# A change to a kernel

A Trainium2 kernel in Tile for eight cores. Each change is traced through the code before it is run; then its result is given, and at the end why.

## The inputs

From the reference program:

~~~python
D_MODEL = 1024
BATCH = 1
SEQ = 256
DEPTH = 2
N_MIXERS = 2
CONV_WIDTH = D_MODEL
CONV_K = 3
N_HEADS = 16
HEAD_DIM = D_MODEL // N_HEADS
ATTN_WIDTH = N_HEADS * HEAD_DIM
MOBA_BLOCK = 256
MOBA_TOPK = 3
Q_CHUNK = 64
N_CONV_LAYERS = (DEPTH + 1) // 2
N_ATTN_LAYERS = DEPTH // 2
EPS = 1e-6
NEG = -1e30
kernel_name = "hybrid_shortconv_moba_gated"
_drawn_inputs = setup_float32
def setup_float32(seed: int = 0) -> dict:
    key = jax.random.key(0)
    ks = jax.random.split(key, 10)
    f32 = jnp.float32
    x = jax.random.normal(ks[0], (BATCH, SEQ, D_MODEL), f32)
    norm_g = 1.0 + 0.02 * jax.random.normal(ks[1], (DEPTH, D_MODEL), f32)
    conv_w_in = jax.random.normal(ks[2], (N_CONV_LAYERS, D_MODEL, 4 * CONV_WIDTH), f32) * D_MODEL ** -0.5
    conv_w = jax.random.normal(ks[3], (N_CONV_LAYERS, CONV_K, CONV_WIDTH), f32) * CONV_K ** -0.5
    conv_w_out = jax.random.normal(ks[4], (N_CONV_LAYERS, CONV_WIDTH, D_MODEL), f32) * CONV_WIDTH ** -0.5
    attn_w_in = jax.random.normal(ks[5], (N_ATTN_LAYERS, D_MODEL, 4 * ATTN_WIDTH), f32) * D_MODEL ** -0.5
    q_norm_g = 1.0 + 0.02 * jax.random.normal(ks[6], (N_ATTN_LAYERS, HEAD_DIM), f32)
    k_norm_g = 1.0 + 0.02 * jax.random.normal(ks[7], (N_ATTN_LAYERS, HEAD_DIM), f32)
    attn_w_out = jax.random.normal(ks[8], (N_ATTN_LAYERS, ATTN_WIDTH, D_MODEL), f32) * ATTN_WIDTH ** -0.5
    return {"x": x, "norm_g": norm_g, "conv_w_in": conv_w_in, "conv_w": conv_w,
            "conv_w_out": conv_w_out, "attn_w_in": attn_w_in, "q_norm_g": q_norm_g,
            "k_norm_g": k_norm_g, "attn_w_out": attn_w_out}
def setup_float32(seed=0):
    import zlib
    import numpy as np
    out = dict(_drawn_inputs(seed))
    spreads = {}
    factors = {'q_norm_g': 8.0, 'k_norm_g': 8.0}
    for name, (base, spread) in spreads.items():
        noise = np.random.default_rng([zlib.crc32(name.encode()), seed]).standard_normal(out[name].shape)
        drawn = base * np.exp(spread * noise) if base else spread * noise
        out[name] = __import__('jax').numpy.asarray(drawn.astype(out[name].dtype))
    for name, factor in factors.items():
        out[name] = (out[name] * factor).astype(out[name].dtype)
    return out
def setup_inputs():
    return {k: jnp.asarray(v).astype(jnp.bfloat16) for k, v in setup_float32(0).items()}
~~~

## The kernel

This version passes the check below.

~~~python
import ml_dtypes
import numpy as np
import concourse.bass as bass
from concourse import mybir
BF = mybir.dt.bfloat16
F16 = mybir.dt.float16
F32 = mybir.dt.float32
AF = mybir.ActivationFunctionType
OP = mybir.AluOpType
AX = mybir.AxisListType.X
SYNC = mybir.DependencyInfo(mybir.DependencyClass.Sync, mybir.DependencyReason.DATA)
EPS = 1e-6
NEG = -1e30
GROUPS = [list(range(8))]
COLS = ("core_a", "core_b", "hbm")
CK = 1536
def input_shard_spec():
    return {
        "conv_w": (None, None, COLS),
        "conv_w_out": (None, None, COLS),
        "attn_w_out": (None, None, COLS),
    }
def _split3(a):
    a = np.asarray(a, np.float64)
    parts = []
    for _ in range(3):
        p = a.astype(ml_dtypes.bfloat16)
        parts.append(p.astype(np.float64))
        a = a - parts[-1]
    return np.stack(parts)
def _alibi_rows():
    slopes = 2.0 ** (-8.0 * np.arange(1, 17) / 16)
    out = np.zeros((8, 6, CK))
    pos = np.arange(256)
    for r in range(8):
        c = out[r]
        c[0:3, 0:256], c[3:6, 0:256] = pos, 1.0
        c[0:3, 768:1024], c[3:6, 768:1024] = 1.0, pos
        for h in range(2):
            s = float(np.float32(slopes[2 * r + h]))
            for t in range(2):
                o = 256 + t * 256 + h * 128
                c[0:3, o:o + 128] = _split3(np.full(128, s))
                c[3:6, o:o + 128] = _split3(-s * pos[t * 128:t * 128 + 128])
            o = 1024 + h * 256
            c[0:3, o:o + 256] = _split3(s * pos)
            c[3:6, o:o + 256] = _split3(np.full(256, -s))
    return out.reshape(48, CK).astype(ml_dtypes.bfloat16)
def kernel(tc, ins, outs):
    nc = tc.nc
    x, out = ins["x"][0], outs[0][0]
    alibi_d = nc.inline_tensor(_alibi_rows(), name="alibi_rows")
    T = [slice(0, 128), slice(128, 256)]
    with (
        tc.sbuf_pool(name="const", bufs=1) as cp,
        tc.sbuf_pool(name="work", bufs=1) as wp,
        tc.psum_pool(name="ps", bufs=1) as pp,
    ):
        def ps(bank, shape, dtype=F32, name="ps"):
            return pp.tile(shape, dtype, name=name, tag=f"bank{bank}")
        xt = [wp.tile([128, 1024], BF, name=f"xt{i}") for i in range(2)]
        xo = wp.tile([128, 2, 128], BF, name="xo")
        wc = [wp.tile([128, 8, 128], BF, name=f"wc{j}") for j in range(4)]
        wa = [wp.tile([128, 8, 128], BF, name=f"wa{j}") for j in range(4)]
        wco = wp.tile([128, 8, 128], BF, name="wco")
        wao = wp.tile([128, 8, 128], BF, name="wao")
        ck = cp.tile([128, CK], BF, name="ck")
        gst = cp.tile([16, 128], BF, name="gst")
        row_in = cp.tile([3, 128], BF, name="row_in")
        gn_in = cp.tile([2, 128], BF, name="gn_in")
        g1bf = cp.tile([128, 1], BF, name="g1bf")
        y_all = [wp.tile([128, 8, 128], BF, name=f"y_all{t}") for t in range(2)]
        h_all = [wp.tile([128, 8, 128], BF, name=f"h_all{t}") for t in range(2)]
        o_all = [wp.tile([128, 8, 128], BF, name=f"o_all{t}") for t in range(2)]
        fin = [wp.tile([128, 8, 128], BF, name=f"fin{t}") for t in range(2)]
        ss_all = wp.tile([128, 8, 2], F32, name="ss_all")
        nc.scalar.preload_act_table_set("natural_log_exp_and_others")
        with (
            tc.collective(replica_groups=GROUPS, sems=10,
                          shared_outs=[t[:] for t in y_all + h_all + o_all + fin] + [ss_all[:]]) as cc,
            tc.manual_schedule(),
        ):
            sem_i = iter(cc.sems)
            def gather(dst, src, pat="R p f -> S p R f", **sizes):
                s = next(sem_i)
                dst = dst if isinstance(dst, bass.AP) else dst[:]
                inc = cc.remote_dma_broadcast_einops(dst, src, remote_sem=s, repeat=pat, **({"sizes": sizes} if sizes else {}))
                return cc.wait_inc(s, inc, acquire=[dst])
            def spread(dst, src):
                return gather(dst, src, "R (q k) f -> S (R q) k f", k=8)
            def mm(o, l, r, start=False, stop=False):
                return nc.tensor.matmul(o, lhsT=l, rhs=r, start=start, stop=stop, skip_group_check=True)
            def tt(o, a, b, op=OP.mult):
                return nc.vector.tensor_tensor(out=o, in0=a, in1=b, op=op)
            def ts(o, a, s1, s2=None, op0=OP.mult, op1=None):
                kw = {} if op1 is None else {"op1": op1}
                return nc.vector.tensor_scalar(out=o, in0=a, scalar1=s1, scalar2=s2, op0=op0, **kw)
            def act(o, i, f, **kw):
                return nc.scalar.activation(out=o, in_=i, func=f, **kw)
            wz = cp.tile([128, 512], BF, name="wz")
            nc.vector.memset(wz[:], 0.0)
            nc.vector.memset(ck[:], 0.0)
            nc.sync.dma_start(out=xt[0][:], in_=x[T[0], :])
            nc.scalar.dma_start(out=gst[:], in_=ins["norm_g"].rearrange("l (k c) -> (l k) c", c=128))
            nc.scalar.dma_start(out=xt[1][:], in_=x[T[1], :])
            nc.scalar.dma_start(out=row_in[0:3, :], in_=ins["conv_w"][0])
            pid = nc.sync.partition_id()
            w_in = ins["conv_w_in"][0].rearrange("(k p) (j n) -> p k j n", p=128, j=4)
            a_in = ins["attn_w_in"][0].rearrange("(k p) (j n) -> p k j n", p=128, j=4)
            KH = [slice(0, 4), slice(4, 8)]
            def load(dst, src, j, after=(None, None)):
                for h, a in zip(KH, after):
                    d = nc.sync.dma_start(out=dst[:, h], in_=src[:, h, j, bass.ds(pid * 128, 128)])
                    if a is not None:
                        tc.add_manual_dep(d.ins, a.ins.name, SYNC)
                return d
            for j in (3, 1, 2, 0):
                load(wc[j], w_in, j)
            nc.sync.dma_start(out=g1bf[:], in_=ins["norm_g"][1, bass.ds(pid * 128, 128)].rearrange("(p o) -> p o", o=1))
            nc.sync.dma_start(out=wco[:], in_=ins["conv_w_out"][0].rearrange("(p k) c -> p k c", k=8))
            nc.sync.dma_start(out=ck[0:6, :], in_=alibi_d[bass.ds(pid * 6, 6), :])
            load(wa[0], a_in, 0)
            wa1_dma = load(wa[1], a_in, 1)
            ident = cp.tile([128, 128], BF, name="ident")
            nident = cp.tile([128, 128], BF, name="nident")
            ident32 = cp.tile([128, 128], F32, name="ident32")
            for tile_, val in ((ident, 1.0), (nident, -1.0)):
                nc.gpsimd.memset(tile_[:], 0.0)
                nc.gpsimd.affine_select(out=tile_[:], in_=tile_[:], compare_op=OP.not_equal, fill=val,
                                        base=0, pattern=[[-1, 128]], channel_multiplier=1)
            for i, n in enumerate(("q_norm_g", "k_norm_g")):
                nc.gpsimd.dma_start(out=gn_in[i:i + 1, :].rearrange("o (h c) -> o h c", h=2),
                                    in_=ins[n][:, :].unsqueeze(1).broadcast_to([1, 2, 64]))
            mask_s = cp.tile([128, 128], BF, name="mask_s")
            mask_t = cp.tile([128, 128], BF, name="mask_t")
            for m, c in ((mask_s, 1), (mask_t, -1)):
                nc.gpsimd.memset(m[:], 0.0)
                nc.gpsimd.affine_select(out=m[:], in_=m[:], compare_op=OP.is_ge, fill=NEG,
                                        base=0, pattern=[[-c, 128]], channel_multiplier=c)
            pid_p = nc.gpsimd.partition_id()
            for t in range(2):
                nc.gpsimd.tensor_copy(out=xo[:, t], in_=xt[t][:, bass.ds(pid_p * 128, 128)])
            ones_h = cp.tile([128, 128], BF, name="ones_h")
            nc.vector.memset(ones_h[:], 0.0)
            nc.vector.memset(ones_h[0:64, 0:64], 1.0 / 64)
            nc.vector.memset(ones_h[64:128, 64:128], 1.0 / 64)
            ones_c = cp.tile([128, 1], BF, name="ones_c")
            nc.vector.memset(ones_c[:], 1.0)
            eps_t = cp.tile([128, 1], F32, name="eps_t")
            nc.vector.memset(eps_t[:], EPS)
            c44 = cp.tile([128, 1], F32, name="c44")
            nc.vector.memset(c44[:], 44.0)
            up = wp.tile([128, 258], BF, name="up")
            nc.vector.memset(up[:, 0:2], 0.0)
            v = [wp.tile([128, 2, 65], BF, name=f"v{t}") for t in range(2)]
            for t in range(2):
                nc.vector.memset(v[t][:, :, 64:65], 1.0)
            nc.vector.tensor_copy(out=ident32[:], in_=ident[:])
            def warm_up(n):
                o = ps(7, [128, 512], name="warm")
                for _ in range(n):
                    nc.tensor.matmul(o[:], lhsT=wz[:, 0:128], rhs=wz[:], start=True, stop=True)
            warm_up(5)
            ssq = wp.tile([128, 2], F32, name="ssq")
            junk = wp.tile([128, 1024], BF, name="junk")
            xT = wp.tile([128, 8, 256], BF, name="xT")
            g2x = cp.tile([128, 8, 2], BF, name="g2x")
            rowc = wp.tile([128, 256], F32, name="rowc")
            srow = wp.tile([128, 256], F32, name="srow")
            s2row = wp.tile([128, 256], F32, name="s2row")
            XH = [slice(0, 512), slice(512, 1024)]
            KQ = [range(4), range(4, 8)]
            for t in range(2):
                act(junk[:], xt[t][:], AF.Square, accum_out=ssq[:, t:t + 1])
            pst = ps(0, [128, 16], BF, name="pst")
            nc.tensor.transpose(pst[:], gst[:], ident[0:16, 0:16])
            nc.vector.tensor_copy(out=g2x[:], in_=pst[:, 0:8].unsqueeze(2).broadcast_to([128, 8, 2]))
            pt = [[ps(1 + 2 * tb + h, [128, 4, 128], BF, name=f"pt{tb}{h}") for h in range(2)] for tb in range(2)]
            def transpose_x(tb, h):
                for k in range(4):
                    nc.tensor.transpose(pt[tb][h][:, k], xt[tb][:, XH[h]][:, k * 128:k * 128 + 128], ident[:])
            def evac_x(tb, h):
                k = slice(4 * h, 4 * h + 4)
                tt(xT[:, k, T[tb]].rearrange("p k (a b) -> p k a b", b=2),
                   pt[tb][h][:].rearrange("p k (a b) -> p k a b", b=2),
                   g2x[:, k].unsqueeze(2).broadcast_to([128, 4, 64, 2]))
            def proj(o, j, t, kh, first=True):
                for k in KQ[kh]:
                    mm(o, wc[j][:, k], xT[:, k, T[t]], start=(first and k == 0), stop=(k == 7))
            for t in range(2):
                for h in range(2):
                    transpose_x(t, h)
                    evac_x(t, h)
            pz, pc = [ps(b, [128, 256], name=f"pj{j}") for b, j in ((5, 3), (6, 1))]
            for t in range(2):
                proj(pz[:, T[t]], 3, t, 0, first=(t == 0))
            psc = ps(0, [128, 4], BF, name="psc")
            nc.tensor.transpose(psc[:, 0:3], row_in[:], ident[0:3, 0:3])
            taps = cp.tile([128, 3, 128], BF, name="taps")
            rows = cp.tile([128, 4], F32, name="rows")
            gn = cp.tile([128, 2], F32, name="gn")
            nc.vector.tensor_copy(out=rows[:, 0:3], in_=psc[:, 0:3])
            for i in range(3):
                ts(taps[:, i], ident[:], rows[:, i:i + 1])
            psr = ps(7, [128, 256], name="psr")
            for t in range(2):
                mm(psr[:, T[t]], ssq[:, t:t + 1].broadcast_to([128, 128]), ident32[:], start=(t == 0), stop=True)
            for t in range(2):
                proj(pz[:, T[t]], 3, t, 1)
            act(rowc[:], psr[:], AF.Ln, scale=1.0 / 1024, bias=eps_t[:])
            act(srow[:], rowc[:], AF.Exp, scale=-0.5)
            act(s2row[:], rowc[:], AF.Exp, scale=-1.0)
            for kh in range(2):
                for t in range(2):
                    proj(pc[:, T[t]], 1, t, kh, first=(t == 0))
            pv = [ps(1 + t, [128, 128], name=f"pv{t}") for t in range(2)]
            for kh in range(2):
                for t in range(2):
                    proj(pv[t][:], 2, t, kh)
            gqk = cp.tile([128, 1], F32, name="gqk")
            g1own = cp.tile([128, 1], F32, name="g1own")
            cs = wp.tile([128, 256], F32, name="cs")
            zs = wp.tile([128, 256], F32, name="zs")
            sg = wp.tile([128, 256], F32, name="sg")
            a0 = wp.tile([128, 256], F32, name="a0")
            y = [wp.tile([128, 128], BF, name=f"y{t}") for t in range(2)]
            tt(zs[:], srow[:], pz[:])
            act(sg[:], zs[:], AF.Relu, bias=c44[:])
            act(sg[:], sg[:], AF.Exp, scale=-1.0, bias=c44[:])
            act(sg[:], sg[:], AF.Ln, bias=1.0)
            act(sg[:], sg[:], AF.Exp, scale=-1.0)
            tt(zs[:], zs[:], srow[:])
            tt(cs[:], s2row[:], pc[:])
            def conv(t):
                pcv[t] = ps(6 - t, [128, 128], name=f"pcv{t}")
                for i in range(3):
                    mm(pcv[t][:], taps[:, i], up[:, 128 * t + i:128 * t + i + 128], start=(i == 0), stop=(i == 2))
            def finish_y(t):
                op = tt(y[t][:], a0[:, T[t]], pb[t][:])
                spread(y_all[t], y[t][:])
                return op
            pb = [ps(3 + t, [128, 128], name=f"pb{t}") for t in range(2)]
            pcv = [None, None]
            for t in range(2):
                tt(up[:, 2 + 128 * t:130 + 128 * t], cs[:, T[t]], pv[t][:])
                conv(t)
            tt(zs[:], zs[:], sg[:])
            for t in range(2):
                proj(pb[t][:], 0, t, 0)
            for t in range(2):
                proj(pb[t][:], 0, t, 1)
            for t in range(2):
                tt(a0[:, T[t]], zs[:, T[t]], pcv[t][:])
            finish_y(0)
            y_done = finish_y(1)
            nc.vector.tensor_copy(out=g1own[:], in_=g1bf[:])
            psg = ps(0, [128, 4], BF, name="psg")
            nc.tensor.transpose(psg[:, 0:2], gn_in[:], ident[0:2, 0:2])
            nc.vector.tensor_copy(out=gn[:], in_=psg[:, 0:2])
            ts(gqk[:], gn[:, 0:1], gn[:, 1:2], 0.125, op1=OP.mult)
            tc.add_manual_dep(wa1_dma.ins, y_done.ins.name, SYNC)
            hT = [wp.tile([128, 128], BF, name=f"hT{t}") for t in range(2)]
            sq1 = [wp.tile([128, 128], BF, name=f"sq1{t}") for t in range(2)]
            ssp = wp.tile([128, 2], F32, name="ssp")
            ph = [ps(1 + t, [128, 128], name=f"ph{t}") for t in range(2)]
            pss = ps(5, [128, 2], name="pss")
            sc0 = [ps(3 + h, [128, 4, 128], name=f"sc0{h}") for h in range(2)]
            rhs_t = ck[:, 256:768].rearrange("p (t h q) -> p t h q", t=2, h=2)
            rhs_s = ck[:, 1024:1536].rearrange("p (h k) -> p h k", h=2)
            for t in range(2):
                mm(ph[t][:], xo[:, t], ident[:], start=True)
            for h in range(2):
                mm(sc0[h][:, 0], ck[:, 768:896], rhs_s[:, h, 0:128], start=True)
                mm(sc0[h][:, 0], ident[:], mask_s[:])
                mm(sc0[h][:, 1], ck[:, 0:128], rhs_t[:, 0, h])
                mm(sc0[h][:, 1], ident[:], mask_t[:])
            warm_up(2)
            for t in range(2):
                for k in range(8):
                    mm(ph[t][:], wco[:, k], y_all[t][:, k], stop=(k == 7))
                h_done = ts(hT[t][:], ph[t][:], g1own[:])
                gather(h_all[t], hT[t][:])
                act(sq1[t][:], ph[t][:], AF.Square)
            mm(pss[:, 0:1], sq1[0][:], ones_c[:], start=True, stop=True)
            sc1 = [ps(6 * h, [128, 4, 128], name=f"sc1{h}") for h in range(2)]
            def prefill1(h):
                mm(sc1[h][:, 0:2], ck[:, 896:1024], rhs_s[:, h], start=True)
                mm(sc1[h][:, 1], ident[:], mask_s[:])
                mm(sc1[h][:, 2], ck[:, 0:128], rhs_t[:, 1, h])
                mm(sc1[h][:, 3], ck[:, 128:256], rhs_t[:, 1, h])
                mm(sc1[h][:, 3], ident[:], mask_t[:])
            prefill1(0)
            ss_mm = mm(pss[:, 1:2], sq1[1][:], ones_c[:], start=True, stop=True)
            prefill1(1)
            ss_done = nc.vector.tensor_copy(out=ssp[:], in_=pss[:])
            gather(ss_all, ssp[:])
            load(wa[3], a_in, 3, (h_done, ss_mm))
            load(wa[2], a_in, 2, (ss_done, ss_done))
            d = nc.sync.dma_start(out=wao[:], in_=ins["attn_w_out"][0].rearrange("(p k) c -> p k c", k=8))
            tc.add_manual_dep(d.ins, ss_done.ins.name, SYNC)
            qk = [ps(1 + t, [128, 4, 128], name=f"qk{t}") for t in range(2)]
            zv = [ps(5 + 2 * t, [128, 2, 128], name=f"zv{t}") for t in range(2)]
            for t in range(2):
                for j in range(2):
                    for k in range(8):
                        mm(qk[t][:, j], wa[j][:, k], h_all[t][:, k], start=(j == 0 and k == 0), stop=(k == 7))
            msc = wp.tile([128, 2], F32, name="msc")
            mse = wp.tile([128, 2], BF, name="mse")
            scol = wp.tile([128, 2], F32, name="scol")
            nc.vector.tensor_reduce(out=msc[:], in_=ss_all[:].rearrange("p r t -> p t r"), axis=AX, op=OP.add)
            ts(msc[:], msc[:], 1.0 / 1024, EPS, op1=OP.add)
            ts(mse[:], msc[:], EPS)
            s2 = [wp.tile([128, 2, 128], BF, name=f"s2{t}") for t in range(2)]
            r = [wp.tile([128, 2, 128], F32, name=f"r{t}") for t in range(2)]
            qn = [wp.tile([128, 128], F16, name=f"qn{t}") for t in range(2)]
            kn = wp.tile([128, 256], F16, name="kn")
            z2 = wp.tile([128, 2, 128], F32, name="z2")
            g2 = wp.tile([128, 2, 128], F32, name="g2")
            HS = [slice(0, 64), slice(64, 128)]
            def qk_norm(t):
                nc.vector.scalar_tensor_tensor(out=qn[t][:], in0=qk[t][:, 0], scalar=gqk[:], in1=r[t][:, 0], op0=OP.mult, op1=OP.mult)
                tt(kn[:, T[t]], qk[t][:, 1], r[t][:, 1])
            def proj2(o, t, j, first):
                for k in range(8):
                    mm(o, h_all[t][:, k], wa[j][:, k], start=(first and k == 0), stop=(k == 7))
            for t in range(2):
                act(s2[t][:], qk[t][:, 0:2], AF.Square)
                if t == 0:
                    act(scol[:], msc[:], AF.Ln)
                    act(scol[:], scol[:], AF.Exp, scale=-0.5)
                mm(qk[t][:, 2:4], mse[:, t:t + 1].broadcast_to([128, 128]), ident[:].unsqueeze(1).broadcast_to([128, 2, 128]))
                mm(qk[t][:, 2:4], ones_h[:], s2[t][:], stop=True)
            for t in range(2):
                act(r[t][:], qk[t][:, 2:4], AF.Ln)
                act(r[t][:], r[t][:], AF.Exp, scale=-0.5)
            for t in range(2):
                proj2(zv[t][:, 0], t, 3, True)
                qk_norm(t)
            for t in range(2):
                act(z2[:, t], zv[t][:, 0], AF.Relu, scale=scol[:, t:t + 1], bias=c44[:])
            mx = [[wp.tile([128, 1], BF, name=f"mx{t}{h}") for h in range(2)] for t in range(2)]
            sc = [sc0, sc1]
            pT = [[wp.tile([128, t + 1, 128], BF, name=f"pT{t}{h}") for h in range(2)] for t in range(2)]
            rinv = [[wp.tile([128, 1], F32, name=f"rinv{t}{h}") for h in range(2)] for t in range(2)]
            y2 = [wp.tile([128, 128], BF, name=f"y2{t}") for t in range(2)]
            y2T = [wp.tile([128, 128], BF, name=f"y2T{t}") for t in range(2)]
            def scores(t):
                for h in range(2):
                    mm(sc[t][h][:, 0:t + 1], qn[t][HS[h]], kn[HS[h], 0:128 * (t + 1)], stop=True)
                    for kb in range(t + 1):
                        mm(sc[t][h][:, t + 1 + kb], kn[HS[h], T[kb]], qn[t][HS[h]])
            def sub_max(t, h):
                nc.vector.tensor_reduce(out=mx[t][h][:], in_=sc[t][h][:, 0:t + 1].rearrange("p a b -> p (a b)"), axis=AX, op=OP.max)
                mm(sc[t][h][:, t + 1:2 * t + 2], mx[t][h][:].broadcast_to([128, 128]),
                   nident[:].unsqueeze(1).broadcast_to([128, t + 1, 128]), stop=True)
            def exps(t, h):
                act(pT[t][h][:], sc[t][h][:, t + 1:2 * t + 2], AF.Exp)
            def weigh(t, h):
                for kb in range(t + 1):
                    mm(sc[t][h][:, 0, 0:65], pT[t][h][:, kb], v[kb][:, h], start=(kb == 0), stop=(kb == t))
            def gate2(t):
                for h in range(2):
                    nc.vector.reciprocal(out=rinv[t][h][:], in_=sc[t][h][:, 0, 64:65])
                for h in range(2):
                    nc.vector.scalar_tensor_tensor(out=y2[t][:, HS[h]], in0=sc[t][h][:, 0, 0:64], scalar=rinv[t][h][:],
                                                   in1=g2[:, t, HS[h]], op0=OP.mult, op1=OP.mult)
            def send_y2(t):
                yT = ps(3 + t, [128, 128], BF, name=f"yT{t}")
                nc.tensor.transpose(yT[:], y2[t][:], ident[:])
                nc.scalar.copy(out=y2T[t][:], in_=yT[:])
                spread(o_all[t], y2T[t][:])
            def pre_out(t):
                mm(pf[t][:], ident[:], xo[:, t], start=True)
                for k in range(8):
                    mm(pf[t][:], y_all[t][:, k], wco[:, k])
            HD = "p (h d) -> p h d"
            scores(0)
            proj2(zv[0][:, 1], 0, 2, False)
            scores(1)
            act(z2[:], z2[:], AF.Exp, scale=-1.0, bias=c44[:])
            act(v[0][:, :, 0:64], zv[0][:, 1].rearrange(HD, h=2), AF.Copy, scale=scol[:, 0:1])
            act(z2[:], z2[:], AF.Ln, bias=1.0)
            sub_max(0, 0)
            sub_max(0, 1)
            proj2(zv[1][:, 1], 1, 2, False)
            sub_max(1, 0)
            sub_max(1, 1)
            exps(0, 0)
            exps(0, 1)
            act(z2[:], z2[:], AF.Exp, scale=-1.0)
            exps(1, 0)
            exps(1, 1)
            def gate_z(t):
                nc.vector.scalar_tensor_tensor(out=g2[:, t], in0=zv[t][:, 0], scalar=scol[:, t:t + 1], in1=z2[:, t], op0=OP.mult, op1=OP.mult)
            pf = [ps(1 + t, [128, 128], name=f"pf{t}") for t in range(2)]
            ts(v[1][:, :, 0:64], zv[1][:, 1].rearrange(HD, h=2), scol[:, 1:2])
            for t in range(2):
                for h in range(2):
                    weigh(t, h)
            for t in range(2):
                gate_z(t)
                gate2(t)
                send_y2(t)
            pre_out(0)
            pre_out(1)
            fo = [wp.tile([128, 128], BF, name=f"fo{t}") for t in range(2)]
            def store(t, p, eng):
                gather(fin[t][p], fo[t][p])
                eng.dma_start(out=out[128 * t + p.start:128 * t + p.stop, :], in_=fin[t][p].rearrange("p r c -> p (r c)"))
            for t in range(2):
                for k in range(8):
                    mm(pf[t][:], o_all[t][:, k], wao[:, k], stop=(k == 7))
                nc.vector.tensor_copy(out=fo[t][:], in_=pf[t][:])
                for p, eng in ([(slice(0, 128), nc.sync)], [(slice(0, 64), nc.scalar), (slice(64, 128), nc.sync)])[t]:
                    store(t, p, eng)
~~~

## The check

Each version is built for the chip and then run in the instruction-level simulator with its race detector on. The run must end, and the outputs must be finite and agree with the reference within bounds. A version can fail by a data race, a semaphore race, a deadlock, NaN or inf, wrong values, a read of memory that it has not written, or a refusal by the build. The simulator fills memory that was never written with NaN and refuses most reads of bytes that still belong to an earlier tile. Tile gives a tile its slot at its first write; tiles of one tag take their slots in the order in which the code first writes them, while other ready work may be reordered; a deadlock over slots is found when the kernel is built.

## Change 1, to the kernel above

~~~diff
--- before.py
+++ after.py
@@ -109,11 +109,13 @@
             a_in = ins["attn_w_in"][0].rearrange("(k p) (j n) -> p k j n", p=128, j=4)
             KH = [slice(0, 4), slice(4, 8)]
             def load(dst, src, j, after=(None, None)):
+                ds = []
                 for h, a in zip(KH, after):
                     d = nc.sync.dma_start(out=dst[:, h], in_=src[:, h, j, bass.ds(pid * 128, 128)])
                     if a is not None:
                         tc.add_manual_dep(d.ins, a.ins.name, SYNC)
-                return d
+                    ds.append(d)
+                return ds
             for j in (3, 1, 2, 0):
                 load(wc[j], w_in, j)
             nc.sync.dma_start(out=g1bf[:], in_=ins["norm_g"][1, bass.ds(pid * 128, 128)].rearrange("(p o) -> p o", o=1))
@@ -192,21 +194,19 @@
                     transpose_x(t, h)
                     evac_x(t, h)
             pz, pc = [ps(b, [128, 256], name=f"pj{j}") for b, j in ((5, 3), (6, 1))]
-            for t in range(2):
+            psr = ps(7, [128, 256], name="psr")
+            def row_sums(t):
+                mm(psr[:, T[t]], ssq[:, t:t + 1].broadcast_to([128, 128]), ident32[:], start=(t == 0), stop=True)
+            for t in range(2):
+                row_sums(t)
                 proj(pz[:, T[t]], 3, t, 0, first=(t == 0))
+            for t in range(2):
+                proj(pz[:, T[t]], 3, t, 1)
             psc = ps(0, [128, 4], BF, name="psc")
             nc.tensor.transpose(psc[:, 0:3], row_in[:], ident[0:3, 0:3])
             taps = cp.tile([128, 3, 128], BF, name="taps")
             rows = cp.tile([128, 4], F32, name="rows")
             gn = cp.tile([128, 2], F32, name="gn")
-            nc.vector.tensor_copy(out=rows[:, 0:3], in_=psc[:, 0:3])
-            for i in range(3):
-                ts(taps[:, i], ident[:], rows[:, i:i + 1])
-            psr = ps(7, [128, 256], name="psr")
-            for t in range(2):
-                mm(psr[:, T[t]], ssq[:, t:t + 1].broadcast_to([128, 128]), ident32[:], start=(t == 0), stop=True)
-            for t in range(2):
-                proj(pz[:, T[t]], 3, t, 1)
             act(rowc[:], psr[:], AF.Ln, scale=1.0 / 1024, bias=eps_t[:])
             act(srow[:], rowc[:], AF.Exp, scale=-0.5)
             act(s2row[:], rowc[:], AF.Exp, scale=-1.0)
@@ -221,15 +221,21 @@
             g1own = cp.tile([128, 1], F32, name="g1own")
             cs = wp.tile([128, 256], F32, name="cs")
             zs = wp.tile([128, 256], F32, name="zs")
+            zr = wp.tile([128, 256], F32, name="zr")
             sg = wp.tile([128, 256], F32, name="sg")
+            gz = wp.tile([128, 256], F32, name="gz")
             a0 = wp.tile([128, 256], F32, name="a0")
             y = [wp.tile([128, 128], BF, name=f"y{t}") for t in range(2)]
+            def sigmoid(o, e):
+                nc.gpsimd.tensor_scalar(out=o, in0=e, scalar1=1.0, scalar2=-1.0, op0=OP.add, op1=OP.pow)
+            nc.vector.tensor_copy(out=rows[:, 0:3], in_=psc[:, 0:3])
+            for i in range(3):
+                ts(taps[:, i], ident[:], rows[:, i:i + 1])
             tt(zs[:], srow[:], pz[:])
-            act(sg[:], zs[:], AF.Relu, bias=c44[:])
-            act(sg[:], sg[:], AF.Exp, scale=-1.0, bias=c44[:])
-            act(sg[:], sg[:], AF.Ln, bias=1.0)
-            act(sg[:], sg[:], AF.Exp, scale=-1.0)
-            tt(zs[:], zs[:], srow[:])
+            act(sg[:], zs[:], AF.Exp, scale=-1.0)
+            for t in range(2):
+                sigmoid(sg[:, T[t]], sg[:, T[t]])
+            tt(zr[:], zs[:], srow[:])
             tt(cs[:], s2row[:], pc[:])
             def conv(t):
                 pcv[t] = ps(6 - t, [128, 128], name=f"pcv{t}")
@@ -241,24 +247,24 @@
                 return op
             pb = [ps(3 + t, [128, 128], name=f"pb{t}") for t in range(2)]
             pcv = [None, None]
+            tt(gz[:, T[0]], zr[:, T[0]], sg[:, T[0]])
             for t in range(2):
                 tt(up[:, 2 + 128 * t:130 + 128 * t], cs[:, T[t]], pv[t][:])
+                proj(pb[t][:], 0, t, 0)
                 conv(t)
-            tt(zs[:], zs[:], sg[:])
-            for t in range(2):
-                proj(pb[t][:], 0, t, 0)
+            tt(gz[:, T[1]], zr[:, T[1]], sg[:, T[1]])
             for t in range(2):
                 proj(pb[t][:], 0, t, 1)
-            for t in range(2):
-                tt(a0[:, T[t]], zs[:, T[t]], pcv[t][:])
-            finish_y(0)
-            y_done = finish_y(1)
+                tt(a0[:, T[t]], gz[:, T[t]], pcv[t][:])
+            y0_done = finish_y(0)
+            finish_y(1)
+            for d in wa1_dma:
+                tc.add_manual_dep(d.ins, y0_done.ins.name, SYNC)
             nc.vector.tensor_copy(out=g1own[:], in_=g1bf[:])
             psg = ps(0, [128, 4], BF, name="psg")
             nc.tensor.transpose(psg[:, 0:2], gn_in[:], ident[0:2, 0:2])
             nc.vector.tensor_copy(out=gn[:], in_=psg[:, 0:2])
             ts(gqk[:], gn[:, 0:1], gn[:, 1:2], 0.125, op1=OP.mult)
-            tc.add_manual_dep(wa1_dma.ins, y_done.ins.name, SYNC)
             hT = [wp.tile([128, 128], BF, name=f"hT{t}") for t in range(2)]
             sq1 = [wp.tile([128, 128], BF, name=f"sq1{t}") for t in range(2)]
             ssp = wp.tile([128, 2], F32, name="ssp")
@@ -294,63 +300,53 @@
             prefill1(1)
             ss_done = nc.vector.tensor_copy(out=ssp[:], in_=pss[:])
             gather(ss_all, ssp[:])
-            load(wa[3], a_in, 3, (h_done, ss_mm))
+            load(wa[3], a_in, 3, (ss_mm, ss_mm))
             load(wa[2], a_in, 2, (ss_done, ss_done))
             d = nc.sync.dma_start(out=wao[:], in_=ins["attn_w_out"][0].rearrange("(p k) c -> p k c", k=8))
             tc.add_manual_dep(d.ins, ss_done.ins.name, SYNC)
+            HS = [slice(0, 64), slice(64, 128)]
+            HD = "p (h d) -> p h d"
             qk = [ps(1 + t, [128, 4, 128], name=f"qk{t}") for t in range(2)]
-            zv = [ps(5 + 2 * t, [128, 2, 128], name=f"zv{t}") for t in range(2)]
-            for t in range(2):
-                for j in range(2):
-                    for k in range(8):
-                        mm(qk[t][:, j], wa[j][:, k], h_all[t][:, k], start=(j == 0 and k == 0), stop=(k == 7))
+            pz2 = [ps(5 + 2 * t, [128, 128], name=f"pz2{t}") for t in range(2)]
             msc = wp.tile([128, 2], F32, name="msc")
             mse = wp.tile([128, 2], BF, name="mse")
             scol = wp.tile([128, 2], F32, name="scol")
-            nc.vector.tensor_reduce(out=msc[:], in_=ss_all[:].rearrange("p r t -> p t r"), axis=AX, op=OP.add)
-            ts(msc[:], msc[:], 1.0 / 1024, EPS, op1=OP.add)
-            ts(mse[:], msc[:], EPS)
+            nscol = wp.tile([128, 2], F32, name="nscol")
             s2 = [wp.tile([128, 2, 128], BF, name=f"s2{t}") for t in range(2)]
             r = [wp.tile([128, 2, 128], F32, name=f"r{t}") for t in range(2)]
             qn = [wp.tile([128, 128], F16, name=f"qn{t}") for t in range(2)]
             kn = wp.tile([128, 256], F16, name="kn")
             z2 = wp.tile([128, 2, 128], F32, name="z2")
             g2 = wp.tile([128, 2, 128], F32, name="g2")
-            HS = [slice(0, 64), slice(64, 128)]
-            def qk_norm(t):
-                nc.vector.scalar_tensor_tensor(out=qn[t][:], in0=qk[t][:, 0], scalar=gqk[:], in1=r[t][:, 0], op0=OP.mult, op1=OP.mult)
-                tt(kn[:, T[t]], qk[t][:, 1], r[t][:, 1])
-            def proj2(o, t, j, first):
-                for k in range(8):
-                    mm(o, h_all[t][:, k], wa[j][:, k], start=(first and k == 0), stop=(k == 7))
-            for t in range(2):
-                act(s2[t][:], qk[t][:, 0:2], AF.Square)
-                if t == 0:
-                    act(scol[:], msc[:], AF.Ln)
-                    act(scol[:], scol[:], AF.Exp, scale=-0.5)
-                mm(qk[t][:, 2:4], mse[:, t:t + 1].broadcast_to([128, 128]), ident[:].unsqueeze(1).broadcast_to([128, 2, 128]))
-                mm(qk[t][:, 2:4], ones_h[:], s2[t][:], stop=True)
-            for t in range(2):
-                act(r[t][:], qk[t][:, 2:4], AF.Ln)
-                act(r[t][:], r[t][:], AF.Exp, scale=-0.5)
-            for t in range(2):
-                proj2(zv[t][:, 0], t, 3, True)
-                qk_norm(t)
-            for t in range(2):
-                act(z2[:, t], zv[t][:, 0], AF.Relu, scale=scol[:, t:t + 1], bias=c44[:])
             mx = [[wp.tile([128, 1], BF, name=f"mx{t}{h}") for h in range(2)] for t in range(2)]
             sc = [sc0, sc1]
             pT = [[wp.tile([128, t + 1, 128], BF, name=f"pT{t}{h}") for h in range(2)] for t in range(2)]
             rinv = [[wp.tile([128, 1], F32, name=f"rinv{t}{h}") for h in range(2)] for t in range(2)]
             y2 = [wp.tile([128, 128], BF, name=f"y2{t}") for t in range(2)]
             y2T = [wp.tile([128, 128], BF, name=f"y2T{t}") for t in range(2)]
+            def proj_qk(t, j):
+                for k in range(8):
+                    mm(qk[t][:, j], wa[j][:, k], h_all[t][:, k], start=(j == 0 and k == 0), stop=(k == 7))
+            def proj_zv(o, t, j, ks=range(8)):
+                for k in ks:
+                    mm(o, h_all[t][:, k], wa[j][:, k], start=(k == 0), stop=(k == 7))
+            def mean_sq(t):
+                mm(qk[t][:, 2:4], mse[:, t:t + 1].broadcast_to([128, 128]), ident[:].unsqueeze(1).broadcast_to([128, 2, 128]))
+                mm(qk[t][:, 2:4], ones_h[:], s2[t][:], stop=True)
+            def inv_rms(t):
+                act(r[t][:], qk[t][:, 2:4], AF.Ln)
+                act(r[t][:], r[t][:], AF.Exp, scale=-0.5)
+            def qk_norm(t):
+                nc.vector.scalar_tensor_tensor(out=qn[t][:], in0=qk[t][:, 0], scalar=gqk[:], in1=r[t][:, 0], op0=OP.mult, op1=OP.mult)
+                tt(kn[:, T[t]], qk[t][:, 1], r[t][:, 1])
             def scores(t):
                 for h in range(2):
                     mm(sc[t][h][:, 0:t + 1], qn[t][HS[h]], kn[HS[h], 0:128 * (t + 1)], stop=True)
                     for kb in range(t + 1):
                         mm(sc[t][h][:, t + 1 + kb], kn[HS[h], T[kb]], qn[t][HS[h]])
+            def row_max(t, h):
+                nc.vector.tensor_reduce(out=mx[t][h][:], in_=sc[t][h][:, 0:t + 1].rearrange("p a b -> p (a b)"), axis=AX, op=OP.max)
             def sub_max(t, h):
-                nc.vector.tensor_reduce(out=mx[t][h][:], in_=sc[t][h][:, 0:t + 1].rearrange("p a b -> p (a b)"), axis=AX, op=OP.max)
                 mm(sc[t][h][:, t + 1:2 * t + 2], mx[t][h][:].broadcast_to([128, 128]),
                    nident[:].unsqueeze(1).broadcast_to([128, t + 1, 128]), stop=True)
             def exps(t, h):
@@ -358,12 +354,15 @@
             def weigh(t, h):
                 for kb in range(t + 1):
                     mm(sc[t][h][:, 0, 0:65], pT[t][h][:, kb], v[kb][:, h], start=(kb == 0), stop=(kb == t))
-            def gate2(t):
-                for h in range(2):
-                    nc.vector.reciprocal(out=rinv[t][h][:], in_=sc[t][h][:, 0, 64:65])
-                for h in range(2):
-                    nc.vector.scalar_tensor_tensor(out=y2[t][:, HS[h]], in0=sc[t][h][:, 0, 0:64], scalar=rinv[t][h][:],
-                                                   in1=g2[:, t, HS[h]], op0=OP.mult, op1=OP.mult)
+            def sig2(t):
+                act(z2[:, t], pz2[t][:], AF.Exp, scale=nscol[:, t:t + 1])
+                sigmoid(z2[:, t], z2[:, t])
+            def gate_z(t):
+                nc.vector.scalar_tensor_tensor(out=g2[:, t], in0=pz2[t][:], scalar=scol[:, t:t + 1], in1=z2[:, t], op0=OP.mult, op1=OP.mult)
+            def gate2(t, h):
+                nc.vector.reciprocal(out=rinv[t][h][:], in_=sc[t][h][:, 0, 64:65])
+                nc.vector.scalar_tensor_tensor(out=y2[t][:, HS[h]], in0=sc[t][h][:, 0, 0:64], scalar=rinv[t][h][:],
+                                               in1=g2[:, t, HS[h]], op0=OP.mult, op1=OP.mult)
             def send_y2(t):
                 yT = ps(3 + t, [128, 128], BF, name=f"yT{t}")
                 nc.tensor.transpose(yT[:], y2[t][:], ident[:])
@@ -373,35 +372,61 @@
                 mm(pf[t][:], ident[:], xo[:, t], start=True)
                 for k in range(8):
                     mm(pf[t][:], y_all[t][:, k], wco[:, k])
-            HD = "p (h d) -> p h d"
+            nc.vector.tensor_reduce(out=msc[:], in_=ss_all[:].rearrange("p r t -> p t r"), axis=AX, op=OP.add)
+            ts(msc[:], msc[:], 1.0 / 1024, EPS, op1=OP.add)
+            ts(mse[:], msc[:], EPS)
+            proj_qk(0, 0)
+            proj_qk(0, 1)
+            act(s2[0][:], qk[0][:, 0:2], AF.Square)
+            proj_qk(1, 0)
+            mean_sq(0)
+            proj_qk(1, 1)
+            act(scol[:], msc[:], AF.Ln)
+            inv_rms(0)
+            act(scol[:], scol[:], AF.Exp, scale=-0.5)
+            act(s2[1][:], qk[1][:, 0:2], AF.Square)
+            mean_sq(1)
+            qk_norm(0)
+            ts(nscol[:], scol[:], -1.0)
+            inv_rms(1)
             scores(0)
-            proj2(zv[0][:, 1], 0, 2, False)
+            for h in range(2):
+                row_max(0, h)
+            proj_zv(pz2[0][:], 0, 3)
+            for h in range(2):
+                sub_max(0, h)
+            proj_zv(pz2[1][:], 1, 3)
+            sig2(0)
+            qk_norm(1)
+            for h in range(2):
+                exps(0, h)
+            sig2(1)
             scores(1)
-            act(z2[:], z2[:], AF.Exp, scale=-1.0, bias=c44[:])
-            act(v[0][:, :, 0:64], zv[0][:, 1].rearrange(HD, h=2), AF.Copy, scale=scol[:, 0:1])
-            act(z2[:], z2[:], AF.Ln, bias=1.0)
-            sub_max(0, 0)
-            sub_max(0, 1)
-            proj2(zv[1][:, 1], 1, 2, False)
+            vt = [ps(1 + t, [128, 128], name=f"vt{t}") for t in range(2)]
+            gate_z(0)
+            row_max(1, 0)
+            row_max(1, 1)
+            proj_zv(vt[0][:], 0, 2)
+            proj_zv(vt[1][:], 1, 2, range(4))
             sub_max(1, 0)
+            proj_zv(vt[1][:], 1, 2, range(4, 8))
             sub_max(1, 1)
-            exps(0, 0)
-            exps(0, 1)
-            act(z2[:], z2[:], AF.Exp, scale=-1.0)
+            act(v[0][:, :, 0:64], vt[0][:].rearrange(HD, h=2), AF.Copy, scale=scol[:, 0:1])
             exps(1, 0)
             exps(1, 1)
-            def gate_z(t):
-                nc.vector.scalar_tensor_tensor(out=g2[:, t], in0=zv[t][:, 0], scalar=scol[:, t:t + 1], in1=z2[:, t], op0=OP.mult, op1=OP.mult)
-            pf = [ps(1 + t, [128, 128], name=f"pf{t}") for t in range(2)]
-            ts(v[1][:, :, 0:64], zv[1][:, 1].rearrange(HD, h=2), scol[:, 1:2])
+            ts(v[1][:, :, 0:64], vt[1][:].rearrange(HD, h=2), scol[:, 1:2])
+            gate_z(1)
+            pf = [ps(5 + 2 * t, [128, 128], name=f"pf{t}") for t in range(2)]
             for t in range(2):
                 for h in range(2):
                     weigh(t, h)
-            for t in range(2):
-                gate_z(t)
-                gate2(t)
-                send_y2(t)
+            for h in range(2):
+                gate2(0, h)
+            send_y2(0)
             pre_out(0)
+            for h in range(2):
+                gate2(1, h)
+            send_y2(1)
             pre_out(1)
             fo = [wp.tile([128, 128], BF, name=f"fo{t}") for t in range(2)]
             def store(t, p, eng):
~~~

### Trace

1. Hunks in diff order.
 - `load` returns a list of two DMAs.
 - `psr` (bank 7) and its row sums move ahead of and between the `pz` matmuls (bank 5). The second half of `pz` precedes `psc` (bank 0).
 - `rows`/`taps` writes move down. `zr` and `gz` are new SBUF tiles.
 - The conv sigmoid becomes Exp plus a GpSimd `(e+1)^-1`. `zs*srow` goes to `zr`.
 - `pb` (banks 3, 4) interleaves with `conv` (banks 6, 5). Both `wa[1]` halves depend on `y0_done`.
 - `wa[3]` halves depend on `ss_mm`.
 - `zv` splits into `pz2` (banks 5, 7) and `vt` (banks 1, 2). `pf` moves from banks 1, 2 to 5, 7.
 - The attention phase is reordered. `nscol` is new, and the gate sigmoid runs on GpSimd.

2. `load`: the only caller using the result is `wa1_dma = load(wa[1], a_in, 1)`, consumed by `for d in wa1_dma:` with `d.ins`. The other calls discard it. `h_done` and the return of `finish_y(1)` are merely unused. No list reaches a place that wants an instruction.

3. Can the new edges block the sync queue for ever? Both `wa[1]` halves now wait for the `y[0]` multiply. Its inputs need `wc` (3, 1, 2, 0), issued on sync before `wa[0]` and `wa[1]`; `xt[0]` also earlier on sync; and `xt[1]`, `gst` and `row_in` on the scalar queue. Nothing `y[0]` needs sits behind `wa[1]`. `y0_done` is also earlier than the old `y_done`. For `wa[3]`, `ss_mm` needs `sq1[1]`, hence `y_all`, `wco` and `xo`, all issued earlier. No cycle.

4. PSUM, first layer.
 - Bank 7: `warm`, then `psr`. `row_sums(0)` has `start=True`, clearing the bank's bits. `row_sums(1)` writes columns 128..255 with bits clear and overwrites; the `pz` matmuls between lie in bank 5. The reader, Ln into `rowc`, precedes `warm_up(2)`.
 - Bank 5: `pz` t=0, k=0 starts, t=1 does not; k=4..7 accumulate afterwards over bits already set. Correct sums.
 - Bank 0: `pst`, `psc`, `psg`, `sc1[0]`. The `psc` copy now comes after the `pv` matmuls, yet before `psg`'s transpose. `taps` is written before `conv(0)` reads it.

5. Is a bank taken while its earlier tile still has a later reader? `pcv[0]` takes bank 6 after `tt(cs[:], s2row[:], pc[:])`; `pcv[1]` takes bank 5 after `tt(zs[:], srow[:], pz[:])`. `pb` takes 3 and 4 after the `pt[1]` evacuations. `ph` takes 1, 2 after the `up` products read `pv`; `sc0` takes 3, 4 after both `finish_y`. Every release precedes the next first write in code order.

6. `conv` inputs: `conv(0)` reads `up` columns 0..129: zeros at 0, 1 and products at 2..129. `conv(1)` reads 128..257, with 128, 129 from trip 0. `proj(pb[t][:], 0, t, 0)` starts its own bank, and kh=1 continues it. Nothing unwritten is read.

7. Gate arithmetic: `zs` is srow·z and stays intact. `sg = exp(-zs)`, then GpSimd gives 1/(1+e). `zr = zs*srow`, `gz = zr*sg`, `a0 = gz*pcv`: the same product as before. The removed 44 clamp guards only z below about -44. Weights scaled by 1024^-0.5 on normalised rows give values of order one, so exp stays small and finite. 1+e is positive, so the power is defined.

8. Is the GpSimd operand legal? Its tiles `sg` and `z2` are SBUF; the Trainium skill's PSUM page states that GpSimd cannot touch PSUM, and none is touched, because ACT evacuates `pz2` through Exp first. Input and output are the identical slice, partition for partition, so a core reads only its own partitions. The Trainium skill does not say whether `pow` is accepted there; this stays a small residual doubt.

9. Second layer, bank 1/2: `qk[t]` starts at j=0, k=0; j=1 overwrites clear columns. `mean_sq` columns 256..511 also have clear bits, so the `mse` matmul overwrites and `ones_h` adds. For t=1, `proj_qk(1, 0)`, `mean_sq(0)`, `proj_qk(1, 1)` are in different banks, so no clear hits the other. `s2[1]` is written before `mean_sq(1)`.

10. `vt` takes banks 1, 2: last `qk` readers are `qk_norm(0)` and `qk_norm(1)`, both printed above `scores(1)`. `vt[1]` runs k=0..3, then `sub_max(1, 0)` in bank 0, then k=4..7 without start; it accumulates properly.

11. `pz2` takes bank 5 after `ss_done` reads `pss`, bank 7 after `warm`. Its readers are `sig2` and `gate_z`. `pf` first writes bank 5 in `pre_out(0)` and bank 7 in `pre_out(1)`, both after `gate_z(1)`. `yT0` takes bank 3 and `yT1` bank 4 after `gate2(0, 0)` and `gate2(0, 1)`. No slot cycle.

12. New name `nscol`: written by `ts(nscol[:], scol[:], -1.0)` after scol's final Exp, before `sig2(0)`. So z2 = exp(-scol·z), then its sigmoid, and `gate_z` multiplies by scol·z. `scol` is Ln'd, then Exp'd after `inv_rms(0)`, with no reader between.

13. Scores: could `weigh`'s start erase live data? The Trainium skill's PSUM page says `first_mm` clears bits, not data. Columns 0..64 are rewritten after `row_max`, and `exps` has consumed the transposed columns. For t=1, kb=0 starts and kb=1 adds. `v[0]` and `v[1]` are both written above the `weigh` loop, with the ones column set at the beginning.

14. Semaphores: gathers still run y0, y1, h0, h1, ss, o0, o1, then three for `fin`: ten, matching `sems=10`, in the same order. `send_y2(0)` needs only `gate2(0, ·)`; moving `pre_out(0)` between the sends alters no increment. The added GpSimd work needs only data from earlier exchanges, so it adds no cross-core cycle.

15. Weighing: no ordering, bank or value fault emerged. Space growth is about 2 KiB per partition. The riskiest new access is `vt` reusing the `qk` banks, closed by `qk_norm(1)` standing before `scores(1)`; the remaining doubt is the GpSimd power operation. A pass is forecast.

Verdict before the run: it passes the check (chance of passing: 86 in 100).

### Result

The version was refused by the build.

~~~text
AssertionError: tensor_scalar on nc.gpsimd: op0=add and op1=pow must each be one of bypass, add, subtract, mult, max, min, is_equal, is_gt, is_ge, is_le, is_lt, the Pool engine's TENSOR_SCALAR op set (neuron-cc: NCC_IXCG966 "Instruction engine check failed (Pool)"; a bit-vector op pair is a Vector-engine-only form there, NCC_IBIR766). not_equal and the bit-vector ops run on nc.vector.tensor_scalar; divide, pow, mod and abs_max on neither engine's tensor_scalar
~~~

## Trying a fix

The build refuses `tensor_scalar` on `nc.gpsimd` because op1=pow lies outside the Pool engine's TENSOR_SCALAR set; op0=add is in the set. Step 8 doubted exactly this operation without deciding it. The one source is the `sigmoid` helper added by the change, which evaluates (e+1)^-1. It serves all four gate slices: two of `sg`, and both `z2[:, t]` through `sig2`. The message also bars pow and divide from `nc.vector.tensor_scalar`, so moving the line to that engine is no cure. A repair can supply 1+e by a permitted operation and then its reciprocal. GpSimd can keep the addition, and `nc.vector.reciprocal`, already used for `rinv`, can invert the same SBUF slice. Mending the helper cures both layers and keeps the new order and the shorter activation chain.

~~~diff
--- before.py
+++ after.py
@@ -228,5 +228,6 @@
             y = [wp.tile([128, 128], BF, name=f"y{t}") for t in range(2)]
             def sigmoid(o, e):
-                nc.gpsimd.tensor_scalar(out=o, in0=e, scalar1=1.0, scalar2=-1.0, op0=OP.add, op1=OP.pow)
+                nc.gpsimd.tensor_scalar(out=o, in0=e, scalar1=1.0, scalar2=None, op0=OP.add)
+                nc.vector.reciprocal(out=o, in_=o)
             nc.vector.tensor_copy(out=rows[:, 0:3], in_=psc[:, 0:3])
             for i in range(3):
~~~

The sole pow disappears, add is listed as accepted, and the reciprocal of 1+e is the intended sigmoid. Tile orders Exp, addition, reciprocal and multiply through the same slice. The Vector queue gains four instructions; each waits only on earlier activations and projections, none of which needs a later Vector result, so no cycle forms. No tile or PSUM bank is added. The remaining risk is another fault in the large reordering, hidden because the first run stopped during the build. Chance of passing: 87 in 100.

The patched version passed the check.

The pass confirms that both halves of the sigmoid build and that the reordered kernel gives right values; the patched version was not run on a chip. The patch cures the fault. It gives up finishing the sigmoid on GpSimd: Vector takes the reciprocals, the first two ahead of the `zr` product. The forecast's "each waits only on earlier activations and projections" is false: each reciprocal also waits for its GpSimd addition.

## Why change 1 failed

An instruction must use only operations that its engine accepts for that form, whatever its shapes, banks and place in the order. The accepted list comes from the build's message. Before the change the gates formed 1/(1+e) on ScalarE, by `Ln` with `bias=1.0` and then `Exp` with `scale=-1.0`, so no power was asked of any engine.

On a chip. The build refuses this version, so no program exists and nothing reaches a chip.

The trace in hindsight. Step 8 looked at the right instruction and checked memory space and partitions, but left the op pair open as a small doubt. Step 15 repeated the doubt and still forecast a pass. Step 7's "then GpSimd gives 1/(1+e)" was false, since the build refuses that instruction. A sign of the risk was printed: no line of the passing kernel used `OP.pow`, and its gates reached the reciprocal by Ln and Exp. The exact op list appeared only in the message.

Step 7's reading of the removed clamp holds: `Relu` with bias 44 acts only below -44, and the patched version passed without it. Step 15's space growth of about 2 KiB agrees with `zr` and `gz` at 1024 bytes each per partition plus 8 for `nscol`. Step 9's "are in different banks" is not true of all three calls: `proj_qk(1, 0)` and `proj_qk(1, 1)` both write `qk[1]` in bank 2, and only `mean_sq(0)` writes bank 1. Its conclusion that no clear does harm stands, because `start` is set only at `j == 0 and k == 0`. The other arguments on banks and ordering in steps 3 to 5 and 9 to 11, and step 14's count of the gathers, concern lines that the patch left alone, and the patched version's pass agrees with them.

To carry over. When a change moves arithmetic to `nc.gpsimd.tensor_scalar`, check `op0` and `op1` each against the Pool op set; `pow` is refused there and on the Vector engine's `tensor_scalar` too. An op that occurs nowhere else in the passing kernel deserves more than a small doubt.
